# A change to a kernel

A Trainium2 kernel in raw Bass. Each change is traced through the code before it is run; then its result is given, and at the end why.

## The inputs

From the reference program:

~~~python
D_MODEL = 1024
BATCH = 1
SEQ = 512
DEPTH = 1
D_MIX = D_MODEL
POOL_WIDTH = D_MIX // 4
POOL_WINDOWS = (2, 4, 8, 16)
POOL_GROUP = POOL_WIDTH // len(POOL_WINDOWS)
ATT_WIDTH = D_MIX - POOL_WIDTH
HEAD_DIM = 64
N_ATT_HEADS = ATT_WIDTH // HEAD_DIM
DILATED_GROUPS = ((128, 1), (512, 4), (2048, 16))
ATT_BLOCK = 128
N_BUCKETS = 32
MAX_DISTANCE = 2048
N_EXPERTS = 32
TOP_K = 4
D_FF = D_MODEL
SWIGLU_LIMIT = 7.0
SWIGLU_ALPHA = 1.702
MOE_BLOCK = 128
RMS_EPS = 1e-5
NEG_INF = -1e30
kernel_name = 'hybrid_pool_dilated_attn_moe'
_drawn_inputs = setup_inputs
def setup_inputs(seed: int = 0) -> dict:
    key = jax.random.key(seed)
    ks = jax.random.split(key, 16)
    f32 = jnp.float32
    n_in = POOL_WIDTH + 3 * ATT_WIDTH
    nrm = lambda k, shape, scale: jax.random.normal(k, shape, f32) * scale
    return {
        'x': jax.random.normal(ks[0], (BATCH, SEQ, D_MODEL), f32),
        'norm1_g': 1.0 + nrm(ks[1], (DEPTH, D_MODEL), 0.05),
        'w_in': nrm(ks[2], (DEPTH, D_MODEL, n_in), D_MODEL ** -0.5),
        'pool_w': nrm(ks[3], (DEPTH, len(POOL_WINDOWS), POOL_GROUP, POOL_GROUP), POOL_GROUP ** -0.5),
        'pool_scale': 1.0 + nrm(ks[4], (DEPTH, POOL_WIDTH), 0.1),
        'rel_bias': nrm(ks[5], (N_BUCKETS, N_ATT_HEADS), 0.5),
        'w_out': nrm(ks[6], (DEPTH, D_MIX, D_MODEL), D_MIX ** -0.5),
        'norm2_g': 1.0 + nrm(ks[7], (DEPTH, D_MODEL), 0.05),
        'router_w': nrm(ks[8], (DEPTH, D_MODEL, N_EXPERTS), D_MODEL ** -0.5),
        'router_b': nrm(ks[9], (DEPTH, N_EXPERTS), 0.01),
        'w_gate_up': nrm(ks[10], (DEPTH, N_EXPERTS, D_MODEL, 2 * D_FF), D_MODEL ** -0.5),
        'b_gate_up': nrm(ks[11], (DEPTH, N_EXPERTS, 2 * D_FF), 0.02),
        'w_down': nrm(ks[12], (DEPTH, N_EXPERTS, D_FF, D_MODEL), D_FF ** -0.5),
        'b_down': nrm(ks[13], (DEPTH, N_EXPERTS, D_MODEL), 0.02),
        'final_g': 1.0 + nrm(ks[14], (D_MODEL,), 0.05),
    }
def setup_inputs(seed=0):
    import zlib
    import numpy as np
    out = dict(_drawn_inputs(seed))
    spreads = {}
    factors = {'b_gate_up': 5.538, 'b_down': 6.299}
    for name, (base, spread) in spreads.items():
        noise = np.random.default_rng([zlib.crc32(name.encode()), seed]).standard_normal(out[name].shape)
        drawn = base * np.exp(spread * noise) if base else spread * noise
        out[name] = __import__('jax').numpy.asarray(drawn.astype(out[name].dtype))
    for name, factor in factors.items():
        out[name] = (out[name] * factor).astype(out[name].dtype)
    return out
~~~

## The kernel

This version passes the check below. Parts that the changes do not touch are left out, as marked.

~~~python
import math
from contextlib import ExitStack
import concourse.bass as bass
import numpy as np
from concourse import mybir
F32 = mybir.dt.float32
F16 = mybir.dt.float16
I32 = mybir.dt.int32
U32 = mybir.dt.uint32
ALU = mybir.AluOpType
ACT = mybir.ActivationFunctionType
AX = mybir.AxisListType
P = 128
D = 1024
S = 512
TT = S // P
KT = D // P
POOL_W = 256
WINDOWS = (2, 4, 8, 16)
PG = POOL_W // 4
HEADS = 12
DH = 64
PAIRS = HEADS // 2
ATT_W = HEADS * DH
BUCKETS = 32
MAX_DIST = 2048
BRANCHES = ((128, 1), (512, 4), (2048, 16))
E = 32
TOPK = 4
FF = 1024
EPS = 1e-5
LIMIT = 7.0
ALPHA = 1.702
MASKED = -1e30
CH = 32
NCH = 3
JT = NCH * CH
BLOCKS = -(-S // JT)
LISTS = NCH + 1
PAIR = NCH
Q = D // 4
UNIT = 2048
RING = 18
MIX_RING = 12
MIXR = KT * S + 64
WORK = 12288
IN_UNITS = 10
OUT_UNITS = 4
PRE = IN_UNITS + OUT_UNITS
V_UNITS = 3
V_GROUPS = 2 * TT
GROUPS = V_GROUPS + 2 * (IN_UNITS - V_UNITS)
JOB_UNITS = 12
FREED = JOB_UNITS - 2
EARLY = 4
LEAST = 2
AHEAD = NCH - 1
HALF = 6
SOON = 2
JOBS_MAX = 56
COUNT_MAX = 2 + NCH * JOBS_MAX
FAR = 4096
SKIP = 16384
RLEN = 640
C_ID, C_TRI, C_ONE = 0, 128, 256
C_IOTA = 384
C_TOK = 416
C_CNT = 432
C_INVW = 464
C_SKIPJ = 466
C_PART = 467
C_TOK4 = 468
C_FIRST = 472
C_AFTER = 473
C_BEFORE = C_AFTER + 56
C_LIMITS = C_BEFORE + 56
C_EVEN = C_LIMITS + 5
C_SKIPG = C_EVEN + 32
C_LATER = C_SKIPG + 1
C_SLOT = C_LATER + E
C_END = C_SLOT + JT
ROWS = 5
BSPLIT = 4
BPIECE = 5 * Q // BSPLIT
BSTEP = CH // BSPLIT
def bucket_of(dist):
    exact = BUCKETS // 2
    nf = np.maximum(dist, 1).astype(np.float32)
    large = exact + (np.log(nf / np.float32(exact)) / np.float32(math.log(MAX_DIST / exact))
                     * np.float32(BUCKETS - exact)).astype(np.int32)
    return np.where(dist < exact, dist, np.minimum(large, BUCKETS - 1))
# ... lines 92 to 126 left out
def tri(i):
    return i * (i + 1) // 2
def program(nc, x, w_in, w_out, norm1, norm2, final_g, rel_bias, pool_w, pool_scale, router_w,
# ... lines 130 to 132 left out
    bias_by_dist = nc.dram_tensor("bias_by_dist", [HEADS, RLEN], F32).ap()
    h2_rows = nc.dram_tensor("h2_rows", [S * 4, Q], F32).ap()
    y_rows = nc.dram_tensor("y_rows", [S * TOPK * 4, Q], F32).ap()
    with ExitStack() as ctx:
        def sb(name, shape, dt=F32):
            return ctx.enter_context(nc.sbuf_tensor(name, shape, dt))
        def sem(name):
            return ctx.enter_context(nc.semaphore(name))
        def psum(name, banks):
            return ctx.enter_context(nc.psum_tensor(name, [P, 512 * banks], F32))
        bank01, bank2, bank3, bank4, bank56, bank7 = (psum("bank01", 2), psum("bank2", 1), psum("bank3", 1),
                                                      psum("bank4", 1), psum("bank56", 2), psum("bank7", 1))
        bank = [bank01[:, 0:512], bank01[:, 512:1024], bank2, bank3, bank4, bank56[:, 0:512], bank56[:, 512:1024], bank7]
        tail = {2: bank01, 3: bank56}
        arena = sb("arena", [P, MIX_RING * UNIT + MIXR + WORK])
        ring = arena[:, 0:RING * UNIT].rearrange("p (s n) -> p s n", s=RING)
# ... lines 149 to 153 left out
        cst = sb("cst", [P, C_END])
# ... lines 155 to 162 left out
        ident = cst[:, C_ID:C_ID + P]
# ... lines 164 to 204 left out
        before = work[:, o + 1248:o + 1280]
# ... lines 206 to 220 left out
        def ranked(k, t):
            return ring[:, 2 * k + t // 2, (t % 2) * D:(t % 2 + 1) * D]
        def final_rank(t):
            return ring[:, 6 + t // 2, (t % 2) * D:(t % 2 + 1) * D]
        def tail_diag(t, k):
            a = ((t - 2) * (TOPK - 1) + k - 1) * P
            return ring[:, MIX_RING + 1, a:a + P]
        def final_sum(t):
            return tail[t][:, :] if t in tail else xs[:, t, :]
        def final_out(t):
            return ring[:, 8 + t // 2, (t % 2) * D:(t % 2 + 1) * D]
# ... lines 232 to 238 left out
        xT = hT[:, 2:4, :].rearrange("p a (c n) -> p (a c) n", c=2)
# ... lines 240 to 244 left out
        two_full = [sem(f"two_full{u}") for u in range(0, JOB_UNITS, 2)]
# ... lines 246 to 273 left out
        op_done = sem("op_done")
# ... lines 275 to 281 left out
        first_done, x_first = sem("first_done"), sem("x_first")
        out_used = sem("out_used")
        x2_done = sem("x2_done")
# ... lines 285 to 311 left out
        def logit_bank(t):
            return bank[6][:, t * E:(t + 1) * E] if t < TT - 1 else bank[7][:, 0:E]
        def part_bank(t):
            return bank[7][:, P:2 * P] if t < TT - 1 else bank[1][:, 2 * P:3 * P]
        def mix_slot(n):
            return (n + MIX_RING - IN_UNITS + KT) % MIX_RING
        block = ctx.enter_context(nc.Block())
        @block.sync
        def _(sp):
            def groups_before(n):
                return V_GROUPS + 2 * max(n - V_UNITS, 0)
            def load_x(t):
                sp.dma_start(xs[:, t, :], xv[t]).then_inc(x_in[t], 16)
            load_x(0)
            sp.dma_start(cst[:, :], consts).then_inc(cst_in, 16)
            load_x(1)
            for n in range(PRE):
# ... lines 329 to 345 left out
            def ring_slot(half, u):
                return u + JOB_UNITS if half and u < HALF else u
            def wait_read(job, u, low=None):
                if u + 2 == KT:
                    sp.wait_ge(gu_done, low + AHEAD)
                elif u + 2 == JOB_UNITS:
                    sp.wait_ge(dn_done, low + AHEAD)
                else:
                    sp.wait_ge(units_used, job * FREED + (u + 2 - (u >= KT)))
            def load_two(e, u, half):
                if u < KT:
                    src = w_gate_up[bass.ds(e, 1)].rearrange("e (p m k) n -> (e m) p (k n)", p=P, k=2)[u // 2]
                else:
                    src = w_down[bass.ds(e, 1)].rearrange("e (p m k) n -> (e m) p (k n)", p=P, k=4)[(u - KT) // 2]
                a = ring_slot(half, u)
                sp.dma_start(ring[:, a:a + 2, :].rearrange("p u n -> p (u n)"), src).then_inc(two_full[u // 2], 16)
            for n in range(0, KT, 2):
                sp.wait_ge(proj_done, groups_before(IN_UNITS - KT + n + 2))
                load_two(0, n, 0)
            sp.wait_ge(pv_done, PAIRS)
            sp.wait_ge(two_full[1], 16)
            load_two(1, 2, 1)
            sp.wait_ge(out_used, 2)
# ... lines 369 to 372 left out
            sp.dma_start(h2_rows.rearrange("(t p r) q -> t p (r q)", t=TT, p=P)[TT - 1], hbuf[:, (TT - 1) % 2, :])\
                .then_inc(h2_last, 16)
            sp.wait_ge(two_full[0], 16)
            load_two(1, 0, 1)
            for c in range(NCH):
# ... lines 378 to 381 left out
            sp.wait_ge(h2_last, 16)
            sp.wait_ge(two_full[2], 16)
            load_two(1, 4, 1)
            sp.wait_ge(jobs_done, 2)
            def load_part(e, job, half, units, free_of, low=None):
                for u in units:
                    wait_read(free_of, u, low)
                    sp.sem_inc(waited_sp, 1)
                    sp.wait_ge(two_full[u // 2], job * 16)
                    sp.sem_inc(waited_sp, 1)
                    load_two(e, u, half)
            def counted(job):
                return sp.value_load(jobs_i[0:1, 3, bass.ds(job, 1)], min_val=4, max_val=COUNT_MAX)
            def expert(job):
                return sp.value_load(jobs_i[0:1, 0, bass.ds(job, 1)], min_val=0, max_val=E - 1)
            ahead, rest, late = range(0, EARLY, 2), range(EARLY, HALF, 2), range(HALF, JOB_UNITS, 2)
            def two_jobs(pair, halves, first=False):
                for half in halves:
                    job = pair * 2 + (1 + half)
                    e_next = expert(pair * 2 + (2 + half))
                    load_part(e_next, pair * 2 + (2 + half), half, ahead, pair * 2 + half)
                    if first:
                        load_part(e_next, pair * 2 + (2 + half), half, rest, pair * 2 + half)
                    load_part(expert(job), job, 1 - half, late, pair * 2 + half, counted(job))
                    if not first:
                        load_part(e_next, pair * 2 + (2 + half), half, rest, pair * 2 + half)
# ... lines 408 to 420 left out
            def jobs_before(col):
                return sp.value_load(njobs_i[0:1, col:col + 1], min_val=E - 2, max_val=JOBS_MAX - 2)
            def read_rank(k):
                sp.wait_ge(units_used, more * 2 * FREED + 2 * (k + 1))
                sp.sem_inc(waited_sp, 1)
                sp.dma_start(ring[:, 2 * k:2 * k + 2, :].rearrange("p u (t d) -> p (u t) d", d=D), by_rank[k])\
                    .then_inc(ranks_in[k], 16)
# ... lines 428 to 448 left out
        def _(pe):
# ... lines 450 to 455 left out
            def transposes(src, groups, parts=range(2)):
                for g in parts:
                    if groups >= 2:
                        pe.wait_ge(tr_act if g == 0 else tr_dve, groups // 2)
                    for k in range(4):
                        mm = pe.transpose(bank[4 + g][:, k * P:(k + 1) * P],
                                          src[:, (4 * g + k) * P:(4 * g + k + 1) * P], ident)
                    mm.then_inc(tr_done, 1)
            def flip_h(t):
                pe.wait_ge(h_done, t + 1)
                transposes(hbuf[:, t % 2, :], 2 * t)
            groups = [0]
            def projection_bank():
                n = groups[0]
                groups[0] += 1
                if n >= 2:
                    pe.wait_ge(proj_act, n - 1)
                return bank[n % 2]
            def project_unit(unit):
                pe.wait_ge(mix_full[mix_slot(unit)], 16)
                for half in range(2):
                    w = ring[:, mix_slot(unit), :].rearrange("p (k n) -> p k n", k=KT)
                    b = projection_bank()
                    for k in range(KT):
                        mm = pe.matmul(b[:, :], w[:, k, half * P:(half + 1) * P], hT[:, k, :],
                                       start=(k == 0), stop=(k == KT - 1))
                        if k == KT - 1:
                            mm.then_inc(proj_done, 1)
                        if k % 4 == 3:
                            yield
# ... lines 486 to 500 left out
            def scores(pr, i):
                n = TT * pr + i
                if n >= 1:
                    pe.wait_ge(score_read, n)
                else:
                    pe.wait_ge(r_copied, 2)
                for h in range(2):
                    r = slice(h * DH, (h + 1) * DH)
                    mm = pe.matmul(bank[2 + h][:, 0:(i + 1) * P], qk[r, pr % 2, 0, i * P:(i + 1) * P],
                                   qk[r, pr % 2, 1, 0:(i + 1) * P], start=True, stop=True)
                mm.then_inc(score_done, 1)
            def flip(pr, i):
                n = TT * pr + i
                pe.wait_ge(norm_done, 2 * (n + 1))
                if n >= 1:
                    pe.wait_ge(pt_dve, n)
                    pe.wait_ge(pt_act, n)
                for h in range(2):
                    for kb in range(i + 1):
                        a = (tri(i) + kb) * P
                        mm = pe.transpose(bank[4 + h][:, kb * P:(kb + 1) * P], prob[:, h, a:a + P], ident)
                mm.then_inc(pt_done, 1)
            def values(pr, i):
# ... lines 524 to 534 left out
                if i == TT - 1:
                    mm.then_inc(pv_done, 1)
            def project_out(t, n, ks):
                b = bank[2 * (t % 2) + n][:, :]
                for k in ks:
                    s = mix_slot(IN_UNITS + k // 2)
                    if t == 0 and n == 0 and k % 2 == 0:
                        pe.wait_ge(mix_full[s], 16 * ((IN_UNITS + k // 2) // MIX_RING + 1))
                    c = (k % 2) * D + n * 512
                    mm = pe.matmul(b, mixT[:, k, t * P:(t + 1) * P], ring[:, s, c:c + 512],
                                   start=(k == 0), stop=(k == KT - 1))
                    if n == 1 and k == KT - 1:
                        mm.then_inc(op_done, 1)
                    elif t == TT - 1 and n == 0 and k == KT - 1:
                        mm.then_inc(op_half, 1)
                    elif t == TT - 1 and n == 1 and k % 2 == 1:
                        mm.then_inc(out_used, 1)
            def first_tile_parts():
                pe.wait_ge(proj_act, GROUPS)
                pe.wait_ge(pool_out, 2)
                pe.wait_ge(att_out, PAIRS - 3)
                for u in range(2 * (KT - 2)):
                    k, n = u // 2, u % 2
                    if k == KT - 3 and n == 0:
                        pe.wait_ge(att_out, PAIRS - 2)
                    project_out(0, n, range(k, k + 1))
                    if u % 3 == 2:
                        yield
            def second_tile_parts():
                pe.wait_ge(score_read, TT * PAIRS)
                for k in range(KT - 2):
                    for n in range(2):
                        project_out(1, n, range(k, k + 1))
                    if k % 2 == 1:
                        yield
                pe.wait_ge(att_out, PAIRS - 1)
                for tile in range(2):
                    for n in range(2):
                        project_out(tile, n, range(KT - 2, KT - 1))
                yield
# ... lines 575 to 581 left out
            for a in range(2):
                mm = pe.matmul(bank[2 + a][0:HEADS, 0:RLEN // 2], relb[:, :],
                               sel_sb[:, a * RLEN // 2:(a + 1) * RLEN // 2], start=True, stop=True)
            mm.then_inc(r_mm, 1)
            for _ in project_unit(V_UNITS + 1):
                pass
            for it in range(PAIRS + 1):
# ... lines 589 to 604 left out
                        values(it - 1, i)
                for _ in ahead:
                    pass
                if it in (1, 2):
                    m = it - 1
                    if m == 0:
                        pe.wait_ge(pooled, 4)
                    else:
                        pe.wait_ge(pool_out, 1)
                    for g in range(2):
                        r = slice(g * PG, (g + 1) * PG)
                        mm = pe.matmul(bank[7][r, :], pw[r, m, :], pa[r, m, 8:8 + S], start=True, stop=True)
                    mm.then_inc(poolmm, 1)
            def keep_warm(n, cols=512):
                for _ in range(n):
                    pe.matmul(bank[5][:, 0:cols], ident, cst[:, 0:cols], start=True, stop=True)
            def flip_h2(t):
                pe.wait_ge(x2_done, t + 1)
                transposes(xs[:, t, :], 2 * (TT + t))
            def route(t):
                pe.wait_ge(tr_act, TT + t + 1)
                pe.wait_ge(tr_dve, TT + t + 1)
                if t == 0:
                    pe.wait_ge(router_scaled, 1)
                for k in range(KT):
                    j = k % 4
                    mm = pe.matmul(part_bank(t)[j * E:(j + 1) * E, :], rw[:, k, 0:E], hT[:, k, t * P:(t + 1) * P],
                                   start=(k < 4), stop=(k >= 4), tile_position=(0, j * E))
                    if t == TT - 1 and k == KT // 2 - 1:
                        mm.then_inc(half_routed, 1)
                mm.then_inc(route_done, 1)
            def merge(t):
                pe.wait_ge(part_copied, t + 1)
                if 0 < t < TT - 1:
                    pe.wait_ge(lg_copied, t)
                if t == SOON:
                    pe.wait_ge(early_idx, 1)
                pe.matmul(logit_bank(t), part[:, t % 2, :], stack, start=True, stop=True).then_inc(lg_done, 1)
            pe.wait_ge(pool_out, 2)
            pe.wait_ge(att_out, PAIRS)
# ... lines 645 to 653 left out
            project_out(2, 1, range(KT))
            route(0)
            flip_h2(1)
            merge(0)
            pe.wait_ge(x2_done, 2)
            def ranks(tiles, b):
                for t in tiles:
                    for u in range(t + 1):
                        mm = pe.matmul(b[:, t * E:(t + 1) * E], tri16 if u == t else ones16, mask[:, u, :],
                                       start=(u == 0), stop=(u == t))
                return mm
            def counts(tiles, b):
                for t in range(tiles):
                    mm = pe.matmul(b, ones16, mask[:, t, :], start=(t == 0), stop=(t == tiles - 1))
                return mm
            last = TT - 1
            def out_step(k, n):
                project_out(last, n, range(k, k + 1))
            for k in range(2):
                for n in range(2):
                    out_step(k, n)
            route(1)
            out_step(2, 0)
            merge(1)
            out_step(2, 1)
            flip_h2(2)
            out_step(3, 0)
            out_step(3, 1)
            pe.wait_ge(mask_done, SOON)
            pe.wait_ge(x2_done, SOON + 1)
            ranks(range(SOON), bank[1])
            counts(SOON, bank[1][:, SOON * E:(SOON + 1) * E]).then_inc(early_ranked, 1)
            for k in range(KT // 2, KT - 2):
                out_step(k, 0)
            pe.wait_ge(early_hot, 1)
            for t in range(SOON):
                mm = pe.matmul(bank[6][:, P:P + 3], hot[:, t, 0:P], pcol[:, t, :], start=(t == 0), stop=(t == SOON - 1))
            mm.then_inc(early_mm, 1)
            for k in range(KT - 2, KT):
                out_step(k, 0)
            route(2)
            out_step(KT // 2, 1)
            merge(2)
            out_step(KT // 2 + 1, 1)
            out_step(KT // 2 + 2, 1)
            pe.wait_ge(x2_half, 1)
            transposes(xs[:, last, :], 2 * (TT + last), range(1))
            out_step(KT - 1, 1)
            pe.wait_ge(x2_done, TT)
            transposes(xs[:, last, :], 2 * (TT + last), range(1, 2))
            route(last)
            merge(last)
            def indices(job):
                pe.wait_ge(hot_done, job + 1)
                for c in range(LISTS):
                    for t in range(TT):
                        mm = pe.matmul(bank[7][:, 4 * c:4 * c + 3], hot[:, t, c * P:(c + 1) * P], pcol[:, t, :],
                                       start=(t == 0), stop=(t == TT - 1))
                mm.then_inc(idx_mm, 1)
            def job_table():
                pe.wait_ge(jdiag_done, 1)
                pe.matmul(bank[6][:, 0:ROWS * JOBS_MAX], ones, jdiag, start=True, stop=True).then_inc(jobs_mm, 1)
            def soon_gates(ks):
                for k in ks:
                    if k % 2 == 0:
                        pe.wait_ge(two_full[k // 2], 16)
                    w = ring[:, k, :].rearrange("p (g n) -> p g n", g=2)
                    for j in range(4):
                        pe.matmul(bank[0][j * CH:(j + 1) * CH, :].rearrange("p (g n) -> p g n", g=2),
                                  xT[:, 0, k * CH:(k + 1) * CH], w[:, :, j * Q:(j + 1) * Q],
                                  start=(k == 0), stop=False, tile_position=(0, j * CH))
            pe.wait_ge(x_first, 1)
            soon_gates(range(0, 3))
            pe.wait_ge(mask_done, TT)
            ranks(range(SOON, TT), bank[4]).then_inc(rank_mm, 1)
            counts(TT, bank[1][:, 0:E]).then_inc(cnt_mm, 1)
            soon_gates(range(3, 4))
            indices(0)
            soon_gates(range(4, KT - 1))
            pe.wait_ge(first_done, 1)
            first_chunks = pe.value_load(njobs_i[0:1, 7:8], min_val=LEAST, max_val=NCH)
            keep_warm(4)
            def run_job(job, half, chunks, low, first=False):
                full = job * 16 + 16
                def unit(u):
                    return ring[:, u + JOB_UNITS if half and u < HALF else u, :]
                def gate_step(c, k, freed=None):
                    w = unit(k).rearrange("p (g n) -> p g n", g=2)
                    for j in range(4):
                        mm = pe.matmul(bank[c][j * CH:(j + 1) * CH, :].rearrange("p (g n) -> p g n", g=2),
                                       xT[:, c, k * CH:(k + 1) * CH], w[:, :, j * Q:(j + 1) * Q],
                                       start=(k == 0), stop=(k == KT - 1), tile_position=(0, j * CH))
                    if k == KT - 1:
                        mm.then_inc(gu_done, 1)
                    elif freed or (c == 0 and freed is None):
                        mm.then_inc(units_used, freed or 1)
                def gate_rest(c):
                    for k in range((KT - 1 if c == 0 else KT - 2) if first else KT // 2, KT):
                        if c > 0 and k % 2 == 0:
                            pe.wait_ge(two_full[k // 2], full)
                        gate_step(c, k, 1 if first and c == 1 else None)
                def down_third(k):
                    w = unit(KT + k // 2)[:, (k % 2) * D:(k % 2 + 1) * D]
                    for j in range(4):
                        mm = pe.matmul(bank[4][j * CH:(j + 1) * CH, 0:Q], aT_third[:, k, :], w[:, j * Q:(j + 1) * Q],
                                       start=(k == 0), stop=(k == KT - 1), tile_position=(0, j * CH))
                    if k == KT - 1:
                        mm.then_inc(dn_done, 1)
                def down_pair(k):
                    w = unit(KT + k // 2)[:, (k % 2) * D:(k % 2 + 1) * D]
                    for g in range(2):
                        mm = pe.matmul(bank[3][g * 2 * CH:(g + 1) * 2 * CH, :],
                                       aT_pair[:, k].rearrange("p c s -> p (c s)"), w[:, g * 2 * Q:(g + 1) * 2 * Q],
                                       start=(k == 0), stop=(k == KT - 1), tile_position=(0, g * 2 * CH))
                        if k == KT - 1:
                            mm.then_inc(dn_done, 1)
                    if k % 2 == 1 and k < KT - 1:
                        mm.then_inc(units_used, 1)
                if first:
                    pe.wait_ge(x_first, 2)
                    gate_step(1, 0, 0)
                    job_table()
                    pe.wait_ge(x_first, NCH)
                    with pe.If(chunks > 2):
                        gate_step(2, 0)
                        gate_step(2, 1)
                    gate_step(1, 1, 2)
                else:
                    pe.wait_ge(x_done, job + 1)
                def gate_units(ks):
                    for k in ks:
                        if k % 2 == 0:
                            pe.wait_ge(two_full[k // 2], full)
                        with pe.If(chunks > 2):
                            gate_step(2, k)
                        gate_step(1, k, 1 if first else None)
                        if not first:
                            gate_step(0, k)
# ... lines 792 to 800 left out
                with pe.If(chunks > 2):
                    pe.wait_ge(act_done, low + (AHEAD - 2))
                    for k in range(KT):
                        if k % 4 == 0:
                            pe.wait_ge(two_full[(KT + k // 2) // 2], full)
                        down_third(k)
                with pe.Else():
                    keep_warm(3)
                pe.wait_ge(act_done, low + AHEAD)
                for k in range(KT):
                    if k % 4 == 0:
                        pe.wait_ge(two_full[(KT + k // 2) // 2], full)
                    down_pair(k)
            def listed_job(job, half):
                run_job(job, half,
                        pe.value_load(jobs_i[0:1, 2, bass.ds(job, 1)], min_val=LEAST, max_val=NCH),
                        pe.value_load(jobs_i[0:1, 3, bass.ds(job + 1, 1)], min_val=4, max_val=COUNT_MAX))
            run_job(0, 0, first_chunks, first_chunks + 2, first=True)
            pe.wait_ge(jobs_done, 2)
            pairs = pe.value_load(njobs_i[0:1, 0:1], min_val=E // 2, max_val=JOBS_MAX // 2 - 1)
# ... lines 821 to 824 left out
            def tail_part(t, by, rows, first, last):
                for a in range(2):
                    c = slice(a * D // 2, (a + 1) * D // 2)
                    mm = pe.matmul(tail[t][:, c], by, rows[:, c], start=first, stop=last)
                return mm
            pe.wait_ge(tail_scaled, 1)
            for n, t in enumerate(tail):
                pe.wait_ge(tail_ready, n + 1)
                tail_part(t, ident, xs[:, t, :], True, False)
            for k in range(1, TOPK - 1):
                pe.wait_ge(ranks_in[k], 16)
                for t in tail:
                    tail_part(t, tail_diag(t, k), ranked(k, t), False, False)
            for t in tail:
                pe.wait_ge(last_in[t], 16)
                tail_part(t, tail_diag(t, TOPK - 1), final_rank(t), False, True).then_inc(tail_done, 1)
        @block.scalar
        def _(act):
# ... lines 843 to 846 left out
            def square(src, n):
                act.activation(sq_junk, src, ACT.Square, accum_out=ssq[:, n % TT:n % TT + 1]).then_inc(ssq_done, 1)
            def root(n, k):
                act.activation(rstd[:, n % TT:n % TT + k], ssq[:, n % TT:n % TT + k], ACT.Sqrt,
                               bias=eps, scale=1.0 / D).then_inc(sqrt_done, k)
            def copy_h(t):
                act.wait_ge(tr_done, 2 * t + 1)
                act.activation(hT[:, 0:4, t * P:(t + 1) * P], bank[4][:, :].rearrange("p (k s) -> p k s", k=4),
                               ACT.Copy).then_inc(tr_act, 1)
# ... lines 856 to 865 left out
            def copy_group(dst, width, scale=1.0):
                n = copies[0]
                copies[0] += 1
                act.wait_ge(proj_done, n + 1)
                act.activation(dst, bank[n % 2][:, 0:width], ACT.Copy, scale=scale).then_inc(proj_act, 1)
            def copy_q(pr):
                copy_group(qk[:, pr % 2, 0, :], S, DH ** -0.5)
            def copy_k(pr):
                copy_group(qk[:, pr % 2, 1, :], S)
# ... lines 875 to 911 left out
            def copy_h2(t):
                act.wait_ge(tr_done, 2 * (TT + t) + 1)
                act.activation(hT[:, 0:4, t * P:(t + 1) * P], bank[4][:, :].rearrange("p (k s) -> p k s", k=4),
                               ACT.Copy).then_inc(tr_act, 1)
            def sum_squares2(t):
                act.wait_ge(x2_done, t + 1)
                act.wait_ge(ssq_done, TT + t)
                square(xs[:, t, :], TT + t)
                act.wait_ge(ssq_done, TT + t + 1)
                root(TT + t, 1)
            def copy_part(t):
                act.wait_ge(route_done, t + 1)
                act.activation(part[:, t % 2, :], part_bank(t), ACT.Copy).then_inc(part_copied, 1)
# ... lines 925 to 936 left out
            def load_bias(e):
                act.dma_start(bias_row[0:P:BSTEP, :], biases[bass.ds(e * 4 * BSPLIT, 4 * BSPLIT), :])\
                    .then_inc(bias_in, 16)
# ... lines 940 to 949 left out
                def sigmoid(c):
                    act.wait_ge(gate_clamped, low + (AHEAD - c))
                    act.activation(sg[:, c % 2, :], gu[:, c % 2, 0:Q], ACT.Sigmoid, scale=ALPHA)\
                        .then_inc(sig_done, 1)
# ... lines 954 to 974 left out
        def _(pool):
            steps = [0]
            def link(ins):
                ins.then_inc(pstep, 1)
                steps[0] += 1
                pool.wait_ge(pstep, steps[0])
# ... lines 981 to 989 left out
            def load_table(pr):
                src = bass.AP(bias_by_dist.tensor, 2 * pr * RLEN, [[1, P], [RLEN, 2], [1, S]])
                pool.dma_start(btab[:, pr % 2, :, :], src).then_inc(bt_in[pr % 2], 16)
# ... lines 993 to 1029 left out
            def gather(c, done):
                pool.indirect_dma_start(xg[:, c, :], None, h2_rows,
                                        bass.IndirectOffsetOnAxis(ap=idx_g[:, c:c + 1], axis=0),
                                        bounds_check=last_token, oob_is_err=False).then_inc(done, 16)
            pool.wait_ge(lg_done, SOON)
            pool.memset(xg[:, 0, :], 0.0).then_inc(early_zero, 1)
# ... lines 1036 to 1039 left out
            pool.indirect_dma_start(xg[:, 0, :], None, h2_rows[0:SOON * P * 4, :],
                                    bass.IndirectOffsetOnAxis(ap=idx_g[:, 0:1], axis=0),
                                    bounds_check=soon_token, oob_is_err=False).then_inc(gathered_first[0], 16)
            pool.wait_ge(half_routed, 1)
            pool.memset(xg[:, 1:NCH, :], 0.0).then_inc(xg_zero, 1)
# ... lines 1045 to 1051 left out
            njobs = pool.value_load(njobs_i[0:1, 1:2], min_val=E, max_val=JOBS_MAX - 2)
            pool.wait_ge(x_first, NCH)
            with pool.Fori(0, njobs) as job:
                next_chunks = pool.value_load(jobs_i[0:1, 2, bass.ds(job + 1, 1)], min_val=LEAST, max_val=NCH)
# ... lines 1056 to 1064 left out
                pool.indirect_dma_start(y_rows, bass.IndirectOffsetOnAxis(ap=idx_s[:, 0:1], axis=0), yb_third, None,
                                        bounds_check=last_row, oob_is_err=False).then_inc(scattered, 16)
                pool.wait_ge(y_done, job + 2)
                pool.sem_inc(waited_pool, 1)
                pool.indirect_dma_start(y_halves, bass.IndirectOffsetOnAxis(ap=idx_s[:, 1:2], axis=0), yb_pair, None,
                                        bounds_check=last_pair, oob_is_err=False).then_inc(scattered, 16)
            pool.wait_ge(gathered, pool.value_load(jobs_i[0:1, 4, bass.ds(njobs, 1)], min_val=32,
                                                   max_val=16 * COUNT_MAX))
        @block.vector
        def _(dve):
            steps = [0]
            def link(ins):
                ins.then_inc(step, 1)
                steps[0] += 1
                dve.wait_ge(step, steps[0])
# ... lines 1080 to 1086 left out
            def norm(t, phase):
                if t >= 2 or phase:
                    dve.wait_ge(tr_done, 2 * min(phase * TT + t - 1, TT))
                if phase and t >= 2:
                    dve.wait_ge(h2_out[t % 2], 16 * (t // 2))
                dve.scalar_tensor_tensor(hbuf[:, t % 2, :], xs[:, t, :], rstd[:, t:t + 1], gain[:, :],
                                         ALU.mult, ALU.mult).then_inc(h_done, 1)
            def copy_h(t, phase):
                dve.wait_ge(tr_done, 2 * (phase * TT + t + 1))
                dve.tensor_copy(hT[:, 4:8, t * P:(t + 1) * P], bank[5][:, :].rearrange("p (k s) -> p k s", k=4))\
                    .then_inc(tr_dve, 1)
# ... lines 1098 to 1109 left out
            def invert(n):
                dve.wait_ge(exp_done, 2 * (n + 1))
                if n:
                    dve.wait_ge(norm_done, 2 * n)
                dve.reciprocal(row_inv, row_sum).then_inc(inv_done, 1)
# ... lines 1115 to 1151 left out
            link(dve.tensor_copy(pcol[:, :, 0], cst[:, C_TOK4:C_TOK4 + TT]))
            link(dve.tensor_scalar(pcol[:, :, 2], cst[:, C_TOK4:C_TOK4 + TT], 0.0, 1.0, ALU.mult, ALU.add))
            def residual(t, parts=range(2)):
                last = t == TT - 1
# ... lines 1156 to 1166 left out
            def norm2(t):
                dve.wait_ge(sqrt_done, TT + t + 1)
                link(dve.reciprocal(rstd[:, t:t + 1], rstd[:, t:t + 1]))
                if t == 0:
                    dve.wait_ge(gain_in, 32)
                norm(t, 1)
            def choose_top(t):
                dve.wait_ge(lg_done, t + 1)
                dve.scalar_tensor_tensor(logits[:, t, :], logit_bank(t), rstd[:, t:t + 1], rb[:, :],
                                         ALU.mult, ALU.add).then_inc(lg_copied, 1)
                dve.wait_ge(lg_copied, t + 1)
                link(dve.max(top[:, t, :], logits[:, t, :]))
                link(dve.max_index(topi[:, t, :], top[:, t, :], logits[:, t, :]))
            def choose_mask(t, n=1):
                shape = [P, n, TOPK, E]
                link(dve.tensor_tensor(chose[:, t:t + n], iota.unsqueeze(1).unsqueeze(1).broadcast_to(shape),
                                       topi[:, t:t + n, 0:TOPK].unsqueeze(3).broadcast_to(shape), ALU.is_equal))
                by_expert = chose[:, t:t + n].rearrange("p t k e -> p t e k")
                with nc.allow_low_precision(reason="sums of one 1 at the most"):
                    dve.tensor_reduce(mask[:, t:t + n, :], by_expert, AX.X, ALU.add).then_inc(mask_done, n)
            def choose_place(t):
                dve.wait_ge(mask_done, t + 1)
                link(dve.tensor_tensor_scan(pos4[:, t, :], ones[:, 0:E], mask[:, t, :], -1.0, ALU.mult, ALU.add))
                link(dve.tensor_scalar(pos4[:, t, :], pos4[:, t, :], 4.0, tok[:, t, 0:1], ALU.mult, ALU.add))
            def choose(t):
                choose_top(t)
                choose_mask(t)
                choose_place(t)
            def job_columns(e, n, wait):
                wait(dve.tensor_scalar(job_r, rank[:, :, bass.ds(e, 1)].rearrange("p t e -> p (t e)"),
                                       jobs_f[:, 1, bass.ds(n, 1)] if n is not None else 0.0, float(FAR),
                                       ALU.subtract, ALU.add))
                dve.tensor_copy(pcol[:, :, 1], pos4[:, :, bass.ds(e, 1)].rearrange("p t e -> p (t e)"))
                for t in range(TT):
                    ins = dve.tensor_scalar(hot[:, t, :], slot, job_r[:, t:t + 1], None, ALU.is_equal)
                ins.then_inc(hot_done, 1)
            def job_rows(n, wait):
                dve.wait_ge(idx_mm, n + 1)
                rows = bank[7][:, 0:4 * LISTS].rearrange("p (c n) -> p c n", c=LISTS)
                wait(dve.tensor_copy(job_p.unsqueeze(2), rows[:, :, 2:3]))
                wait(dve.scalar_tensor_tensor(idx_t, job_p.unsqueeze(2).broadcast_to([P, LISTS, 2]), float(-SKIP),
                                              rows[:, :, 0:2],
                                              ALU.mult, ALU.add))
                dve.tensor_scalar(idx_g, idx_t[:, 0:NCH, 0], cst[:, C_SKIPJ:C_SKIPJ + 1], None, ALU.add)\
                    .then_inc(idx_done, 1)
            def rank_tiles(a, b, sums):
                link(dve.scalar_tensor_tensor(rank[:, a:b, :], mask[:, a:b, :], float(-FAR),
                                              sums[:, a * E:b * E].rearrange("p (t e) -> p t e", t=b - a),
                                              ALU.mult, ALU.add))
            def first_columns(a, b, back, done):
                link(dve.tensor_scalar(job_r[:, a:b], rank[:, a:b, 0], back, float(FAR), ALU.subtract, ALU.add))
                dve.tensor_copy(pcol[:, a:b, 1], pos4[:, a:b, 0])
                for t in range(a, b):
                    ins = dve.tensor_scalar(hot[:, t, :], slot, job_r[:, t:t + 1], None, ALU.is_equal)
                ins.then_inc(done, 1)
            def flip_x(c, done=None):
                ins = dve.transpose(xT[:, c, :], xg[:, c, :].rearrange("p (i k) -> p k i", k=KT))
                if done is not None:
                    ins.then_inc(done, 1)
            def flip_first(c):
                dve.wait_ge(gathered_first[c], 16)
                flip_x(c, x_first)
            residual(0)
            norm2(0)
# ... lines 1231 to 1240 left out
            first_columns(0, SOON, 0.0, early_hot)
            link(dve.tensor_scalar(lacking, bank[1][:, SOON * E:SOON * E + 1], float(CH), 0.0, ALU.subtract, ALU.min))
            copy_h(2, 1)
            dve.wait_ge(early_mm, 1)
            link(dve.tensor_copy(job_p[:, 0:1], bank[6][:, P + 2:P + 3]))
            link(dve.scalar_tensor_tensor(idx_t[:, 0, 0:1], job_p[:, 0:1], float(-SKIP), bank[6][:, P:P + 1],
                                          ALU.mult, ALU.add))
            dve.tensor_scalar(idx_g[:, 0:1], idx_t[:, 0, 0:1], cst[:, C_SKIPJ:C_SKIPJ + 1], None, ALU.add)\
                .then_inc(early_idx, 1)
            residual(3, range(1))
            choose(2)
            residual(3, range(1, 2))
            flip_first(0)
            copy_h(3, 1)
            norm2(3)
            choose(3)
            dve.wait_ge(rank_mm, 1)
            rank_tiles(SOON, TT, bank[4])
            first_columns(SOON, TT, lacking, hot_done)
            dve.wait_ge(cnt_mm, 1)
            link(dve.tensor_copy(cnt, bank[1][:, 0:E]))
            link(dve.tensor_tensor(cnt[:, 0:1], cnt[:, 0:1], lacking, ALU.subtract))
            dve.tensor_scalar(rank[:, SOON:TT, 0], rank[:, SOON:TT, 0], lacking, None, ALU.subtract)
            dve.tensor_scalar(njobs_i[:, 7:8], cnt[:, 0:1], float(LEAST * CH), float(LEAST), ALU.is_gt, ALU.add)\
                .then_inc(first_done, 1)
            job_rows(0, link)
            shape = [P, E, BLOCKS - 1]
            link(dve.tensor_tensor(over, cnt.unsqueeze(2).broadcast_to(shape),
                                   cst[:, C_LIMITS:C_LIMITS + BLOCKS - 1].unsqueeze(1).broadcast_to(shape), ALU.is_gt))
            link(dve.tensor_reduce(nblk, over, AX.X, ALU.add))
            link(dve.tensor_tensor(nblk, nblk, cst[:, C_LATER:C_LATER + E], ALU.add))
            link(dve.tensor_tensor_scan(blk_end, ones[:, 0:E], nblk, 0.0, ALU.mult, ALU.add))
            part = cst[:, C_PART:C_PART + 1]
            link(dve.tensor_scalar(before, blk_end, part, 0.0, ALU.is_le, ALU.add, accum_out=jcol[:, 0:1]))
            link(dve.tensor_tensor_reduce(tmp32, before, nblk, 1.0, 0.0, ALU.mult, ALU.add, jcol[:, 1:2]))
            link(dve.tensor_scalar(jcol[:, 0:1], jcol[:, 0:1], float(E - 1), cst[:, C_FIRST:C_FIRST + 1],
                                   ALU.min, ALU.add))
            link(dve.tensor_scalar(tmp32, iota, jcol[:, 0:1], None, ALU.is_equal))
            link(dve.tensor_tensor_reduce(tmp32, tmp32, cnt, 1.0, 0.0, ALU.mult, ALU.add, jcol[:, 2:3]))
            flip_first(1)
            link(dve.tensor_scalar(jcol[:, 3:4], jcol[:, 1:2], part, float(-JT), ALU.subtract, ALU.mult))
            link(dve.tensor_scalar(jcol[:, 6:7], jcol[:, 0:1], 2.0, float(JT), ALU.is_lt, ALU.mult))
            link(dve.tensor_scalar(jcol[:, 3:4], jcol[:, 3:4], jcol[:, 6:7], 0.0, ALU.add, ALU.max))
            link(dve.tensor_tensor(jcol[:, 4:5], jcol[:, 2:3], jcol[:, 3:4], ALU.subtract))
            link(dve.tensor_scalar(jcol[:, 5:6], jcol[:, 4:5], float(LEAST * CH), float(LEAST), ALU.is_gt, ALU.add))
            flip_first(2)
            before_j, after_j = cst[:, C_BEFORE:C_BEFORE + JOBS_MAX], cst[:, C_AFTER:C_AFTER + JOBS_MAX]
            for n, (sums, col) in enumerate(((ident[:, 0:JOBS_MAX], 0), (ident[:, 0:JOBS_MAX], 3),
                                             (ident[:, 0:JOBS_MAX], 5), (before_j, 5), (after_j, 5))):
                ins = dve.tensor_scalar(jdiag[:, n * JOBS_MAX:(n + 1) * JOBS_MAX], sums,
                                        jcol[:, col:col + 1], None, ALU.mult)
            ins.then_inc(jdiag_done, 1)
            pairs = st[:, 60:61]
            dve.tensor_scalar(njobs_i[:, 3:5], blk_end[:, E - 3:E - 1], 2.0, None, ALU.add)
            link(dve.tensor_scalar(tmp32, cst[:, C_EVEN:C_EVEN + E], blk_end[:, E - 1:E], 0.0, ALU.is_lt, ALU.add,
                                   accum_out=pairs))
            dve.tensor_scalar(njobs_i[:, 2:3], pairs, 1.0, None, ALU.subtract)
            dve.tensor_scalar(njobs_i[:, 5:6], pairs, 2.0, -1.0, ALU.mult, ALU.add)
            dve.tensor_scalar(njobs_i[:, 6:7], pairs, 2.0, None, ALU.subtract)
            dve.tensor_scalar(njobs_i[:, 1:2], pairs, 2.0, None, ALU.mult)
            dve.tensor_copy(njobs_i[:, 0:1], pairs).then_inc(jobs_done, 1)
            dve.wait_ge(jobs_mm, 1)
            table = bank[6][:, 0:ROWS * JOBS_MAX].rearrange("p (r n) -> p r n", r=ROWS)
            link(dve.tensor_copy(jobs_f[:, :, :], table))
            dve.tensor_copy(jobs_i[:, :, :], jobs_f[:, :, :]).then_inc(jobs_done, 1)
            gv = gates.rearrange("p (t k) -> p t k", t=TT)
            job_columns(1, None, link)
            link(dve.tensor_copy(keep_s, idx_t[:, :, 1]))
# ... lines 1309 to 1324 left out
            def begin_job(job, link_job):
                dve.wait_ge(y_done, job + 1)
                dve.wait_ge(bias_in, job * 16 + 16)
                dve.sem_inc(waited_dve, 1)
                for n in range(BSPLIT - 1):
                    dve.stream_shuffle(bt[:, n * BPIECE:(n + 1) * BPIECE], bias_row[:, :], [n * BSTEP] * CH)
                last = [(BSPLIT - 1) * BSTEP] * CH
                dve.stream_shuffle(bt[:, 4 * Q - (BPIECE - Q):], bias_row[:, 0:BPIECE - Q], last)
                dve.stream_shuffle(bt_third, bias_row[:, BPIECE - Q:], last).then_inc(bias_spread, 1)
                job_rows(job + 1, link_job)
                dve.wait_ge(bias_spread, job + 1)
                dve.sem_inc(waited_dve, 1)
# ... lines 1337 to 1353 left out
            def scatter_rows(job, link_job):
                dve.wait_ge(scattered, job * 32 + 32)
                dve.tensor_scalar(idx_s[:, 0:1], keep_s[:, 2:3], cst[:, C_SKIPJ:C_SKIPJ + 1], None, ALU.add)
                link_job(dve.tensor_scalar(idx_s[:, 1:2], keep_s[:, PAIR:PAIR + 1], cst[:, C_SKIPG:C_SKIPG + 1], 0.5,
                                           ALU.add, ALU.mult))
            def add_biases(chunks, low):
                dve.sem_inc(waited_dve, 1)
                with dve.If(chunks > 2):
                    dve.wait_ge(dn_done, low + (AHEAD - 2))
                    dve.tensor_tensor(yb_third, bank[4][:, 0:Q], bt_third, ALU.add).then_inc(third_done, 1)
                with dve.Else():
                    dve.sem_inc(third_done, 1)
                dve.wait_ge(dn_done, low + AHEAD)
                dve.tensor_tensor(yb_pair, bank[3][:, :], bt[:, 2 * Q:4 * Q], ALU.add).then_inc(y_done, 1)
            with dve.Fori(0, before_last) as job:
                inner[0] = 0
                def link_job(ins):
                    ins.then_inc(step, 1)
                    inner[0] += 1
                    dve.wait_ge(step, job * STEPS + (base + inner[0]))
# ... lines 1374 to 1395 left out
            def link_end(ins):
                ins.then_inc(step, 1)
                inner[0] += 1
                dve.wait_ge(step, before_last * STEPS + (base + inner[0]))
            def add_rank(k, t, rows):
                return dve.scalar_tensor_tensor(xs[:, t, :], rows, gv[:, t, k:k + 1], xs[:, t, :], ALU.mult, ALU.add)
# ... lines 1402 to 1439 left out
STEPS = 5
def kernel(x, norm1_g, w_in, pool_w, pool_scale, rel_bias, w_out, norm2_g, router_w, router_b,
# ... lines 1442 to 1444 left out
    def a(t):
        return np.ascontiguousarray(np.asarray(t))
# ... lines 1447 to 1455 left out
    cst, sel = constants()
# ... lines 1457 to 1469 left out
    for name, t in ins.items():
        t = np.ascontiguousarray(t)
        arrays[f"in_{name}"] = t
        args.append(nc.dram_tensor(f"in_{name}", t.shape, mybir.dt.from_np(t.dtype), kind="ExternalInput").ap())
    out = nc.dram_tensor("out_0", (S, D), F32, kind="ExternalOutput").ap()
# ... lines 1475 to 1478 left out
~~~

## The check

Each version is built for the chip and then run in the instruction-level simulator with its race detector on. The run must end, and the outputs must be finite and agree with the reference within bounds. A version can fail by a data race, a semaphore race, a deadlock, NaN or inf, wrong values, a read of memory that it has not written, or a refusal by the build. The simulator fills memory that was never written with NaN and refuses most reads of bytes that still belong to an earlier tile. The race detector takes semaphore waits and drains, with what follows from them, as order. Queue order serves between TensorE's matmuls and transposes, except in the row-tile case below; on another engine it does not order a compute instruction's write after an earlier compute instruction's read, whatever the distance. It also counts as data races, when nothing orders them, two engines on one PSUM bank and 32-partition quadrant, reads included; two matmuls from different row tiles of one tiling mode into one bank and quadrant; and two Pool instructions in which different Q7 cores both read or both write the same 16 partitions, the cores being counted from each operand's start partition. A wait on an engine's compute instruction covers its earlier compute instructions. Most reads of SBUF or PSUM bytes last written under another tensor's name are refused, padding included.

## Change 1, to the kernel above

~~~diff
--- before.py
+++ after.py
@@ -617,7 +617,7 @@
                     mm.then_inc(poolmm, 1)
             def keep_warm(n, cols=512):
                 for _ in range(n):
-                    pe.matmul(bank[5][:, 0:cols], ident, cst[:, 0:cols], start=True, stop=True)
+                    pe.matmul(bank[2][:, 0:cols], ident, cst[:, 0:cols], start=True, stop=True)
             def flip_h2(t):
                 pe.wait_ge(x2_done, t + 1)
                 transposes(xs[:, t, :], 2 * (TT + t))
@@ -666,6 +666,15 @@
                 for t in range(tiles):
                     mm = pe.matmul(b, ones16, mask[:, t, :], start=(t == 0), stop=(t == tiles - 1))
                 return mm
+            def soon_gates(ks):
+                for k in ks:
+                    if k % 2 == 0:
+                        pe.wait_ge(two_full[k // 2], 16)
+                    w = ring[:, k, :].rearrange("p (g n) -> p g n", g=2)
+                    for j in range(4):
+                        pe.matmul(bank[0][j * CH:(j + 1) * CH, :].rearrange("p (g n) -> p g n", g=2),
+                                  xT[:, 0, k * CH:(k + 1) * CH], w[:, :, j * Q:(j + 1) * Q],
+                                  start=(k == 0), stop=False, tile_position=(0, j * CH))
             last = TT - 1
             def out_step(k, n):
                 project_out(last, n, range(k, k + 1))
@@ -699,9 +708,13 @@
             pe.wait_ge(x2_half, 1)
             transposes(xs[:, last, :], 2 * (TT + last), range(1))
             out_step(KT - 1, 1)
+            keep_warm(1)
             pe.wait_ge(x2_done, TT)
             transposes(xs[:, last, :], 2 * (TT + last), range(1, 2))
+            pe.wait_ge(x_first, 1)
+            soon_gates(range(0, 1))
             route(last)
+            keep_warm(1, 256)
             merge(last)
             def indices(job):
                 pe.wait_ge(hot_done, job + 1)
@@ -713,17 +726,7 @@
             def job_table():
                 pe.wait_ge(jdiag_done, 1)
                 pe.matmul(bank[6][:, 0:ROWS * JOBS_MAX], ones, jdiag, start=True, stop=True).then_inc(jobs_mm, 1)
-            def soon_gates(ks):
-                for k in ks:
-                    if k % 2 == 0:
-                        pe.wait_ge(two_full[k // 2], 16)
-                    w = ring[:, k, :].rearrange("p (g n) -> p g n", g=2)
-                    for j in range(4):
-                        pe.matmul(bank[0][j * CH:(j + 1) * CH, :].rearrange("p (g n) -> p g n", g=2),
-                                  xT[:, 0, k * CH:(k + 1) * CH], w[:, :, j * Q:(j + 1) * Q],
-                                  start=(k == 0), stop=False, tile_position=(0, j * CH))
-            pe.wait_ge(x_first, 1)
-            soon_gates(range(0, 3))
+            soon_gates(range(1, 3))
             pe.wait_ge(mask_done, TT)
             ranks(range(SOON, TT), bank[4]).then_inc(rank_mm, 1)
             counts(TT, bank[1][:, 0:E]).then_inc(cnt_mm, 1)
@@ -732,7 +735,7 @@
             soon_gates(range(4, KT - 1))
             pe.wait_ge(first_done, 1)
             first_chunks = pe.value_load(njobs_i[0:1, 7:8], min_val=LEAST, max_val=NCH)
-            keep_warm(4)
+            job_table()
             def run_job(job, half, chunks, low, first=False):
                 full = job * 16 + 16
                 def unit(u):
@@ -772,7 +775,6 @@
                 if first:
                     pe.wait_ge(x_first, 2)
                     gate_step(1, 0, 0)
-                    job_table()
                     pe.wait_ge(x_first, NCH)
                     with pe.If(chunks > 2):
                         gate_step(2, 0)
@@ -1257,13 +1259,13 @@
             dve.wait_ge(rank_mm, 1)
             rank_tiles(SOON, TT, bank[4])
             first_columns(SOON, TT, lacking, hot_done)
+            job_rows(0, link)
             dve.wait_ge(cnt_mm, 1)
             link(dve.tensor_copy(cnt, bank[1][:, 0:E]))
             link(dve.tensor_tensor(cnt[:, 0:1], cnt[:, 0:1], lacking, ALU.subtract))
             dve.tensor_scalar(rank[:, SOON:TT, 0], rank[:, SOON:TT, 0], lacking, None, ALU.subtract)
             dve.tensor_scalar(njobs_i[:, 7:8], cnt[:, 0:1], float(LEAST * CH), float(LEAST), ALU.is_gt, ALU.add)\
                 .then_inc(first_done, 1)
-            job_rows(0, link)
             shape = [P, E, BLOCKS - 1]
             link(dve.tensor_tensor(over, cnt.unsqueeze(2).broadcast_to(shape),
                                    cst[:, C_LIMITS:C_LIMITS + BLOCKS - 1].unsqueeze(1).broadcast_to(shape), ALU.is_gt))
@@ -1277,19 +1279,19 @@
                                    ALU.min, ALU.add))
             link(dve.tensor_scalar(tmp32, iota, jcol[:, 0:1], None, ALU.is_equal))
             link(dve.tensor_tensor_reduce(tmp32, tmp32, cnt, 1.0, 0.0, ALU.mult, ALU.add, jcol[:, 2:3]))
-            flip_first(1)
             link(dve.tensor_scalar(jcol[:, 3:4], jcol[:, 1:2], part, float(-JT), ALU.subtract, ALU.mult))
             link(dve.tensor_scalar(jcol[:, 6:7], jcol[:, 0:1], 2.0, float(JT), ALU.is_lt, ALU.mult))
             link(dve.tensor_scalar(jcol[:, 3:4], jcol[:, 3:4], jcol[:, 6:7], 0.0, ALU.add, ALU.max))
             link(dve.tensor_tensor(jcol[:, 4:5], jcol[:, 2:3], jcol[:, 3:4], ALU.subtract))
             link(dve.tensor_scalar(jcol[:, 5:6], jcol[:, 4:5], float(LEAST * CH), float(LEAST), ALU.is_gt, ALU.add))
-            flip_first(2)
             before_j, after_j = cst[:, C_BEFORE:C_BEFORE + JOBS_MAX], cst[:, C_AFTER:C_AFTER + JOBS_MAX]
             for n, (sums, col) in enumerate(((ident[:, 0:JOBS_MAX], 0), (ident[:, 0:JOBS_MAX], 3),
                                              (ident[:, 0:JOBS_MAX], 5), (before_j, 5), (after_j, 5))):
                 ins = dve.tensor_scalar(jdiag[:, n * JOBS_MAX:(n + 1) * JOBS_MAX], sums,
                                         jcol[:, col:col + 1], None, ALU.mult)
             ins.then_inc(jdiag_done, 1)
+            flip_first(1)
+            flip_first(2)
             pairs = st[:, 60:61]
             dve.tensor_scalar(njobs_i[:, 3:5], blk_end[:, E - 3:E - 1], 2.0, None, ALU.add)
             link(dve.tensor_scalar(tmp32, cst[:, C_EVEN:C_EVEN + E], blk_end[:, E - 1:E], 0.0, ALU.is_lt, ALU.add,
~~~

### Trace

1. Hunks in order.
 - `keep_warm` target moves from `bank[5]` to `bank[2]`.
 - `soon_gates` is defined earlier, same body (`bank[0]`, ring slots, `xT`, `two_full`).
 - After `out_step(KT - 1, 1)` comes `keep_warm(1)`. Before `route(last)` come `wait_ge(x_first, 1)` and `soon_gates(range(0, 1))`, and before `merge(last)` comes `keep_warm(1, 256)`.
 - Later `soon_gates` starts at 1.
 - `keep_warm(4)` becomes `job_table()`, removed from `run_job`.
 - DVE `job_rows(0, link)` moves before the `cnt_mm` wait.
 - `flip_first(1)` and `flip_first(2)` move behind `jdiag_done`.

2. Does `keep_warm(1)` overwrite an unread tile-3 sum? `project_out(3, n)` uses `bank[2 + n]`, and the first half sits in `bank[2]`. PE has passed `pe.wait_ge(x2_half, 1)`, the same wait that guards the transpose of the residual's first half in `xs`. The residual body is partly left out, but its printed use makes x2_half follow that half's sum, hence its `bank[2]` read. `residual(3, range(1, 2))` may still run, on `bank[3]`. The Trainium skill's PSUM page makes conflicts per bank and quadrant, so banks 2 and 3 do not meet.

3. The 256-column call comes later still, with no reader of `bank[2]`. `gate_step(2, 0)` then starts with `start=True` on the same engine, and everything here uses row tile 0.

4. `keep_warm(3)` in a job's Else: could an earlier chunk-2 read be pending? Its If branch did not run, so this job has no chunk 2. The previous job ended its down phase behind `act_done >= low + AHEAD`, past chunk 2's count `low`. With low = 4 that is 6 against 4. The read is finished. Calls in the left-out PE lines cannot be judged.

5. Can the early `x_first` wait deadlock? DVE order is `residual(3, range(1, 2))`, `flip_first(0)`, `copy_h(3, 1)`. `route(last)` waits `tr_dve` 8, which only `copy_h(3, 1)` supplies, already behind `flip_first(0)`. Both transpose parts are issued before the new wait. The Pool gather precedes `pool.wait_ge(half_routed, 1)`, so it does not need `route(last)`. No new cycle is made.

6. Early gate, k=0: `two_full[0]` at 16 covers slot 0. `bank[0]` held tile 2; PE has waited `x2_done` 4, so it is read. `xT[:, 0]` is hT row 2, columns 0–255, while `route(last)` reads columns 384–511 and writes `bank[1]` at 256–383. Four column quadrants of `bank[0]` each start once at k=0; later calls give k=1,2, then 3, then 4..6, and `gate_rest(0)` does 7. None is skipped or doubled.

7. `job_rows(0)` earlier: it waits `idx_mm` 1. PE does `counts(...)` with `cnt_mm`, `soon_gates(3)`, then `indices(0)` on `hot_done` 1, which `first_columns` gave beforehand. PE waits `first_done` only afterwards, so no cycle. `bank[7]` was last read by `choose(3)`, before `hot_done`. `bank[1]` counts stay intact until PE passes `first_done`, which follows both reads.

8. Is DVE ordering lost? `job_p`, `idx_t` are linked inside `job_rows`; the old `idx_g` gather was finished at `gathered_first[0]`. The unlinked rewrite of `rank[:, SOON:TT, 0]` now precedes the linked `over`, whose wait covers it long before `job_columns(1)`. Both `cnt` writes are linked. The total of links is unchanged, so `base` and the `step` targets hold.

9. `job_table()` earlier: `jdiag_done` is now raised without needing the later gathers. PE blocks on it after `first_done`; DVE's path between has no PE wait. `bank[6]` columns 0–279 had logits and columns 128–130, all read before `hot_done`. PE then waits `x_first` 2, which DVE supplies after Pool's gather from `idx_done`. DVE's `jobs_mm` wait comes after the flips. The chain ends.

10. Moved flips: `xT[:, 1]` and `xT[:, 2]` overlay hT columns read by routes finished before `choose(3)`. The `jcol` operations remain linked without them. `jdiag` is now written before `xg` chunks 1 and 2 are read; its allocation is left out, so an overlay cannot be checked. `jdiag` stays live until `jobs_mm`, and only `xT` is written in between.

11. Weighing: the riskiest new access is `keep_warm(1)` on `bank[2]`, closed by `pe.wait_ge(x2_half, 1)`; the early `x_first` wait is closed by DVE order. No printed line gives a fault. The remaining doubt is hidden `keep_warm` calls and the place of `jdiag`. A pass is forecast.

Verdict before the run: it passes the check (chance of passing: 82 in 100).

### Result

The version passed the check. It also gave the right result on a Trainium2 chip.

## Why change 1 passed

A near version failed with a data race:

~~~text
PsumBankConflict: PSUM bank conflict (core 0): DVE READ(bank3) and the earlier PE WRITE(bank3) both use PSUM bank 3, partitions 0-31, and nothing orders them: the earlier instruction is PE instruction #668 and engine DVE is only synchronized with PE instructions through #667.
Prior Instruction I-1848 :  PE Matmult out=[dt.float32@bank3_set:[[512, 128], [1, 512]]] in=[dt.float32@cst_set:[[751, 128], [1, 512]], dt.float32@cst_set:[[751, 128], [1, 128]]] start_tensor_calc=True stop_tensor_calc=True tile_size=(128, 128) tile_position=(0, 0) 
[cut]
~~~

From that version to this one:

~~~diff
--- before.py
+++ after.py
@@ -618,5 +618,5 @@
             def keep_warm(n, cols=512):
                 for _ in range(n):
-                    pe.matmul(bank[3][:, 0:cols], ident, cst[:, 0:cols], start=True, stop=True)
+                    pe.matmul(bank[2][:, 0:cols], ident, cst[:, 0:cols], start=True, stop=True)
             def flip_h2(t):
                 pe.wait_ge(x2_done, t + 1)
~~~

The easiest place to break is the new `keep_warm(1)` between `out_step(KT - 1, 1)` and `pe.wait_ge(x2_done, TT)`. For tile 3, `project_out` uses `bank[2 + n]`. `pe.wait_ge(x2_half, 1)` has already passed. Its signal follows, likely since the body is left out, the DVE read of the first half in `bank[2]`. The second half in `bank[3]` is then still due to be read by `residual(3, range(1, 2))`, and the PE wait that covers this read comes only after the warm-up.

So `bank[2][:, 0:cols]` keeps it right. The near version wrote `bank[3][:, 0:cols]`. Its message shows a PE write to bank 3, 512 columns wide with `cst` on both sides, as instruction #668, while DVE is ordered only through #667. Likely #667 is the last matmul of `out_step(KT - 1, 1)`, which carries `op_done`, and the DVE reader is the second residual half. The message does not print that reader's line.

The rule that two engines may not share a PSUM bank and quadrant unordered comes from the message and the Trainium skill's PSUM page. The other changes to order show no fault in the printed waits and program order, though the place of `jdiag` is left out: `copy_h(3, 1)` follows `flip_first(0)` on DVE, and `indices(0)` precedes PE's wait on `first_done`.

The trace in hindsight. Step 2 decided it: bank 2 is free after `x2_half`, while bank 3 is still to be read. Two steps hold false words.

Step 4: "With low = 4 that is 6 against 4". The first job's `low` is `first_chunks + 2`, so a first job with chunk 2 has low 5, and the counts are 7 against 5; low 4 means two chunks. The conclusion stands.

Step 10: "only `xT` is written in between". Before `dve.wait_ge(jobs_mm, 1)`, DVE also writes `tmp32`, `pairs` and columns of `njobs_i`.

Steps 2, 4, 8 and 10 rested partly on left-out lines: the residual's signals, hidden `keep_warm` calls, `base`, and where `jdiag` lies. The pass settles these for the simulated schedule.

To carry over. When a dummy matmul is added between the two halves of a result being drained, check that its PSUM bank is not that of the half whose wait comes after it; the bank of the half whose read TensorE has already waited for serves.
